# A change to a kernel

A Trainium2 kernel in raw Bass. Each change is traced through the code before it is run; then its result is given, and at the end why.

## The inputs

From the reference program:

~~~python
D_MODEL = 2048
BATCH = 1
SEQ = 512
DEPTH = 2
N_EVEN = (DEPTH + 1) // 2
N_ODD = DEPTH // 2
RMS_EPS = 1e-6
DA_HEADS = 8
DA_QK_DIM = 64
DA_V_DIM = 2 * DA_QK_DIM
DA_WIDTH = DA_HEADS * DA_V_DIM
DA_QK_WIDTH = DA_HEADS * 2 * DA_QK_DIM
DA_QBLOCK = 128
GD_HEADS = 8
GD_DK = 128
GD_DV = 128
GD_WIDTH = GD_HEADS * GD_DV
GD_QKV = 2 * GD_HEADS * GD_DK + GD_WIDTH
GD_CONV = 4
GD_CHUNK = 64
EVEN_MIX = DA_WIDTH + GD_WIDTH
EV_A_END = 2 * DA_QK_WIDTH + 2 * DA_WIDTH
EV_SPLITS = (DA_QK_WIDTH, 2 * DA_QK_WIDTH, 2 * DA_QK_WIDTH + DA_WIDTH, EV_A_END, EV_A_END + GD_QKV, EV_A_END + GD_QKV + GD_WIDTH, EV_A_END + GD_QKV + GD_WIDTH + GD_HEADS)
EVEN_IN = EV_A_END + GD_QKV + GD_WIDTH + 2 * GD_HEADS
SW_HEADS = 32
SW_KV_HEADS = 4
SW_GROUP = SW_HEADS // SW_KV_HEADS
SW_HEAD_DIM = 64
SW_WIDTH = SW_HEADS * SW_HEAD_DIM
SW_KV_WIDTH = SW_KV_HEADS * SW_HEAD_DIM
SW_WINDOW = 128
ODD_SPLITS = (SW_WIDTH, SW_WIDTH + SW_KV_WIDTH, SW_WIDTH + 2 * SW_KV_WIDTH)
def setup_inputs(seed: int = 0) -> dict:
    key = jax.random.key(seed)
    ks = jax.random.split(key, 21)
    f32 = jnp.float32
    d = D_MODEL
    def nrm(k, shape, s):
        return jax.random.normal(k, shape, f32) * s
    dt = jnp.exp(jax.random.uniform(ks[14], (N_EVEN, GD_HEADS), f32, math.log(1e-3), math.log(1e-1)))
    return {
        'x': nrm(ks[0], (BATCH, SEQ, d), 1.0),
        'c': nrm(ks[1], (BATCH, d), 1.0),
        'norm_w': 1.0 + nrm(ks[2], (DEPTH, d), 0.02),
        'ada_w': nrm(ks[3], (DEPTH, d, 3 * d), 0.5 * d ** -0.5),
        'ada_b': nrm(ks[4], (DEPTH, 3 * d), 0.02),
        'ev_w_in': nrm(ks[5], (N_EVEN, d, EVEN_IN), d ** -0.5),
        'ev_w_out': nrm(ks[6], (N_EVEN, EVEN_MIX, d), EVEN_MIX ** -0.5),
        'ev_lam_q1': nrm(ks[7], (N_EVEN, DA_QK_DIM), 0.1),
        'ev_lam_k1': nrm(ks[8], (N_EVEN, DA_QK_DIM), 0.1),
        'ev_lam_q2': nrm(ks[9], (N_EVEN, DA_QK_DIM), 0.1),
        'ev_lam_k2': nrm(ks[10], (N_EVEN, DA_QK_DIM), 0.1),
        'ev_diff_norm': 1.0 + nrm(ks[11], (N_EVEN, DA_V_DIM), 0.02),
        'ev_conv_w': nrm(ks[12], (N_EVEN, GD_CONV, GD_QKV), GD_CONV ** -0.5),
        'ev_A_log': jnp.log(jax.random.uniform(ks[13], (N_EVEN, GD_HEADS), f32, 1.0, 16.0)),
        'ev_dt_bias': dt + jnp.log(-jnp.expm1(-dt)),
        'ev_delta_norm': 1.0 + nrm(ks[15], (N_EVEN, GD_DV), 0.02),
        'od_w_in': nrm(ks[16], (N_ODD, d, ODD_IN), d ** -0.5),
        'od_w_out': nrm(ks[17], (N_ODD, SW_WIDTH, d), SW_WIDTH ** -0.5),
        'od_sinks': nrm(ks[18], (N_ODD, SW_HEADS), 0.5),
        'final_norm_w': 1.0 + nrm(ks[19], (d,), 0.02),
    }
def setup_inputs(seed=0):
    import zlib
    import numpy as np
    out = dict(_drawn_inputs(seed))
    spreads = {}
    factors = {'norm_w': 8.0,
     'ada_b': 3.316,
     'ev_lam_q1': 64.0,
     'ev_lam_k1': 64.0,
     'ev_lam_q2': 8.0,
     'ev_lam_k2': 8.0,
     'ev_diff_norm': 8.0,
     'ev_A_log': 3.03,
     'ev_delta_norm': 8.0,
     'od_sinks': 64.0,
     'final_norm_w': 8.382}
    for name, (base, spread) in spreads.items():
        noise = np.random.default_rng([zlib.crc32(name.encode()), seed]).standard_normal(out[name].shape)
        drawn = base * np.exp(spread * noise) if base else spread * noise
        out[name] = jnp.asarray(drawn.astype(out[name].dtype))
    for name, factor in factors.items():
        out[name] = (out[name] * factor).astype(out[name].dtype)
    return out
~~~

## The kernel

This version passes the check below. Parts that the changes do not touch are left out, as marked.

~~~python
from contextlib import ExitStack
import numpy as np
import concourse.bass as bass
from concourse import mybir
F32 = mybir.dt.float32
F32R = mybir.dt.float32r
ALU = mybir.AluOpType
ACT = mybir.ActivationFunctionType
AX = mybir.AxisListType.X
P = 128
D = 2048
T = 512
# ... lines 13 to 15 left out
EPS = 1e-6
# ... lines 17 to 31 left out
def constants():
    p = np.arange(P)
    c = {}
    c["ident"] = np.eye(P)
    c["ones"] = np.ones((P, P))
# ... lines 37 to 39 left out
    c["even"] = np.broadcast_to((p < CS)[:, None], (P, P))
    c["odd"] = np.broadcast_to((p >= CS)[:, None], (P, P))
    j, i = (p % CS)[:, None], np.arange(CS)[None, :]
    lev = [((i >> (l + 1)) == (j >> (l + 1))) & ((i >> l) > (j >> l)) for l in range(6)]
    c["lev"] = np.concatenate([m.astype(np.float64) for m in lev], axis=1)
    c["lev"][:, :CS] *= -1.0
    c["neg"] = np.where(i >= j, 0.0, -BIG)
    c["id64"] = (i == j)
    dist = p[:, None] + (T - P) - np.arange(T)[None, :]
    c["dist0"] = np.where(dist >= 0, dist, BIG)
    c["slope0"] = np.broadcast_to(2.0 ** (-8.0 * np.arange(1, 9) / 8), (P, 8))
    c["slope1"] = np.broadcast_to(2.0 ** (-8.0 * np.arange(1, 33) / 32), (P, 32))
    c["sel"] = (p[:, None] % 64) == 32 * np.arange(2)[None, :]
    first = np.concatenate([np.asarray(c[name], np.float32) for name, _ in CONST_PARTS], axis=1)
    w = np.arange(256)[None, :]
    d1 = p[:, None] + P - w
    band = np.where((d1 >= 0) & (d1 < P), d1, BIG)
    block0 = np.where((d1 >= 0) & (d1 < P) & (w >= P), d1, BIG)
    second = np.concatenate([block0, band, band, band], axis=1).astype(np.float32)
    sums = np.concatenate([np.asarray(c[name], np.float32) for name in ("blk", "even", "odd")], axis=1)
    return np.ascontiguousarray(first), np.ascontiguousarray(second), np.ascontiguousarray(sums)
def build(nc, t, debug=None):
    ctx = ExitStack()
    with ctx:
# ... lines 64 to 123 left out
        tmpK = sb("tmpK", [P, T], where=l0)
        tmpQ = sb("tmpQ", [P, T], where=l0)
# ... lines 126 to 130 left out
        kd = sb("kd", [P, T], where=l0)
# ... lines 132 to 136 left out
        S = sb("S", [P, P], where=l0)
# ... lines 138 to 222 left out
        tanh_ok = sem("tanh_ok")
        silu_ok = sem("silu_ok")
        sqn_ok = sem("sqn_ok")
        ssn_ok = sem("ssn_ok")
        rn_ok = sem("rn_ok")
# ... lines 228 to 237 left out
        kd_ok = sem("kd_ok")
# ... lines 239 to 308 left out
            def __init__(self, eng, s):
                self.eng, self.sem, self.base, self.it, self.per = eng, s, 0, 0, 0
                self.n = 0
            def loop(self, it, per):
                self.base, self.it, self.per, self.n = self.base + self.n, it, per, 0
            def leave(self, rounds):
                assert self.n == self.per, f"{self.sem}: {self.n} steps in the body"
                self.base, self.it, self.per, self.n = self.base + self.per * rounds, 0, 0, 0
            def __call__(self, ins):
                ins.then_inc(self.sem, 1)
                self.n += 1
                wait(self.eng, self.sem, self.it * self.per + (self.base + self.n))
        N_BA, N_L0, N_OUT0, N_KV, N_L1, N_OUT1 = 0, 1, 65, 81, 85, 117
        N_END = 133
        def w_ring(n0):
            return n0 % 2
        def half(it, m, n0):
            return it * (m // 2) + n0 // 2
        tile4 = lambda ap: ap.rearrange("p (t c) -> p t c", t=4)
        lev = lambda l: con("lev")[:, 64 * l:64 * l + 64].unsqueeze(1).to_broadcast([P, 4, 64])
# ... lines 329 to 334 stand in the diff
            return {s: left.get(s, []) + own.get(s, []) for s in {*left, *own}}
        def head_col(ap, h):
            return ap[:, :, bass.ds(h, 1)]
        block = ctx.enter_context(nc.Block())
        @block.sync
        def _(sp):
            sp.dma_start(const[:], t["consts0"]).then_inc(in_rows, 16)
            sp.dma_start(rows[0:16, 0:P], t["c"].rearrange("a (k p) -> (a k) p", p=P)).then_inc(in_rows, 16)
            sp.dma_start(rows[16:48, 0:P], t["norm_w"].rearrange("l (k p) -> (l k) p", p=P)).then_inc(in_rows, 16)
            sp.dma_start(rows[48:64, 0:P], t["final_norm_w"].rearrange("(k p) -> k p", p=P)).then_inc(in_rows, 16)
            sp.dma_start(rows[64:65, 0:P], t["ev_diff_norm"]).then_inc(in_rows, 16)
            sp.dma_start(rows[65:66, 0:P], t["ev_delta_norm"]).then_inc(in_rows, 16)
            sp.dma_start(rows[0:96, P:2 * P], t["ev_conv_w"][0].rearrange("j (k p) -> (j k) p", p=P)).then_inc(in_rows, 16)
            sp.dma_start(rows[0:96, 2 * P:3 * P], t["ada_b"].rearrange("l (k p) -> (l k) p", p=P)).then_inc(in_rows, 16)
            for i in range(2):
                sp.dma_start(x_in[i][:], t["x"][0, i * P:(i + 1) * P, :]).then_inc(in_x[i], 16)
            sp.dma_start(sums[:], t["consts2"]).then_inc(in_const, 16)
            sp.dma_start(dtb[:], t["ev_dt_bias"].partition_broadcast(P)).then_inc(in_const, 16)
            sp.dma_start(alog[:], t["ev_A_log"].partition_broadcast(P)).then_inc(in_const, 16)
            sp.dma_start(sink[:], t["od_sinks"].partition_broadcast(P)).then_inc(in_const, 16)
            for i, name in enumerate(("ev_lam_q1", "ev_lam_k1", "ev_lam_q2", "ev_lam_k2")):
                sp.dma_start(lamv[:, 64 * i:64 * i + 64], t[name].partition_broadcast(P)).then_inc(in_const, 16)
            def load_w(src, col, it, m, n0):
                wait(sp, w_lo_ok, it * (4 * m) + 4 * (n0 - 1))
                sp.dma_start(w_raw[w_ring(n0)][:].rearrange("p (k n) -> p k n", k=KC),
                             src[:, :, bass.ds(col, P)]).then_inc(in_w[w_ring(n0)], 16)
# ... lines 361 to 463 left out
        def _(pe):
# ... lines 465 to 541 left out
            def norm_sums(h, i):
                pe.wait_ge(sqn_ok, h * 2 + i + 1)
                if i == 0:
                    mm(SA0, ones, tmpK[:], start=True, stop=True).then_inc(ssn_ok, 1)
                else:
                    mm(SA1, ones, tmpQ[:], start=True, stop=True).then_inc(ssn_ok, 1)
            def g_rows(h):
                pe.wait_ge(gB_ok, h + 1)
                wait(pe, drn_ok, h)
                for i in range(TT):
                    ins = mm(TR[:, i * P:i * P + P], gB[:, i * P:i * P + P], con("tri"), start=True, stop=True)
                ins.then_inc(gcb_ok, 1)
            def kk_products(h):
                pe.wait_ge(qkn_ok, h * 2 + 2)
                for i in range(TT):
                    for r in range(2):
                        c = slice(i * P + 64 * r, i * P + 64 * r + 64)
                        mm(SA0[R[r], 64 * i:64 * i + 64], ck[:, c], ck[:, c], start=True, stop=True)
                for i in range(TT):
                    for r in range(2):
                        c = slice(i * P + 64 * r, i * P + 64 * r + 64)
                        ins = mm(SA0[R[r], 256 + 64 * i:256 + 64 * i + 64], ck[:, c], cq[:, c], start=True, stop=True)
                ins.then_inc(kk_ok, 1)
            def k_tokens(h):
                for i in range(TT):
                    ins = nc.tensor.transpose(SA1[:, i * P:i * P + P], ck[:, i * P:i * P + P], ident)
                ins.then_inc(ktr_ok, 1)
            def v_tokens(h):
                pe.wait_ge(silu_ok, h * 5 + 3)
                pe.wait_ge(egc_ok, h + 1)
                for i in range(TT):
                    ins = nc.tensor.transpose(TR[:, i * P:i * P + P], cv[:, i * P:i * P + P], ident)
                ins.then_inc(vtr_ok, 1)
# ... lines 575 to 583 left out
            def inverse_first(h):
                ready = settle(h + 1)
                pe.wait_ge(xt0_ok, ready)
                pe.wait_ge(kd_ok, h + 1)
                blocks(SA1, lambda r, i, c: XX[R[r], 1, c], lambda r, i, c: con("id64", R[r])).then_inc(x1_ok, 1)
            def inverse_y(h, l):
                ready = settle(h + 1)
                pe.wait_ge(ct_ok[l], ready)
                blocks(SA0, lambda r, i, c: CT[R[r], i, :], lambda r, i, c: XX[R[r], 0, c]).then_inc(y_ok, 1)
            def inverse_z(h, l):
                ready = settle(h + 1)
                pe.wait_ge(yev_ok[l], ready)
                if l < 5:
                    blocks(SA1, lambda r, i, c: XX[R[r], 1, c], lambda r, i, c: Y[R[r], c])
                blocks(SA1[:, 256:512], lambda r, i, c: Y[R[r], c], lambda r, i, c: XX[R[r], 1, c]).then_inc(z_ok, 1)
            def solve_u(h):
                ready = settle(h + 1)
                pe.wait_ge(xfin_ok, ready)
                pe.wait_ge(vt_ok, h + 1)
                pe.wait_ge(yev_ok[5], h + 1)
                for i in range(TT):
                    for r in range(2):
                        ins = mm(SA0[R[r], i * P:i * P + P], XX[R[r], 1, 64 * i:64 * i + 64],
                                 cv[R[r], i * P:i * P + P], start=True, stop=True)
                ins.then_inc(U_ok, 1)
            def solve_w(h):
                for r, dst in ((0, SA1), (1, TR)):
                    for i in range(TT):
                        ins = mm(dst[:, 64 * i:64 * i + 64], ck[R[r], i * P:i * P + P],
                                 XX[R[r], 1, 64 * i:64 * i + 64], start=True, stop=True)
                    ins.then_inc(W_ok, 1)
            def scan_a(h, c):
                i, r = c // 2, c % 2
                if c == 0:
                    pe.wait_ge(wt_ok, h * 2 + 2)
                pe.wait_ge(S_ok, h * 8 + c + 1)
                mm(GW[R[r], 0:P], WT[:, i, r, :], S[:], start=True, stop=True).then_inc(ws_ok, 1)
            def scan_b(h, c):
                i, r = c // 2, c % 2
                cc = slice(c * CS, c * CS + CS)
                if c == 0:
                    wait(pe, gy_ok, h)
                pe.wait_ge(vn_ok, h * 8 + c + 1)
                mm(GO[:, cc], S[:], qg[:, cc], start=True, stop=False)
                ins = mm(GO[:, cc], vnew[R[r], :], qkd[R[r], i, :], start=False, stop=True)
                if c < 7:
                    ins = mm(GW[:, P:2 * P], kd[R[r], i * P:i * P + P], vnew[R[r], :], start=True, stop=True)
                ins.then_inc(so_ok, 1)
# ... lines 632 to 635 left out
            def av_tokens(h):
                pe.wait_ge(raw_in, h * 4 + 4)
                pe.wait_ge(wt_ok, h * 2 + 2)
                for i in range(TT):
                    ins = nc.tensor.transpose(TR[:, i * P:i * P + P], raw[:, 3 + i * P:3 + i * P + P], ident)
                ins.then_inc(avt_ok, 1)
            def scores(h, b):
# ... lines 643 to 649 left out
                for m, dst in ((0, SA0), (1, SA1)):
                    mm(dst[:, 0:E], aq[R[m], b * P:b * P + P], ak[R[m], 0:E], start=True, stop=True).then_inc(sc_ok, 1)
# ... lines 652 to 672 left out
            def ada_stage(h, i):
                pe.wait_ge(ada_used, h * 32 + 16 * (i + 1))
                if i == 0:
                    if isinstance(h, int):
                        pe.wait_ge(gates_ok, 2)
                    else:
                        pe.wait_ge(dy_ok, h)
                else:
                    pe.wait_ge(ada_out, h * 2 + 1)
                for j in range(4):
                    ins = mm(OA[:, j:j + 1], ada_acc[:, j * P:j * P + P], ones[:, 0:1], start=True, stop=True)
                ins.then_inc(ada_sum, 1)
            def tail_stages(h):
                st = {}
                for c in range(2, 8):
                    st.setdefault(3 * (c - 2), []).append(lambda c=c: scan_a(h, c))
                    st.setdefault(3 * (c - 2) + 2, []).append(lambda c=c: scan_b(h, c))
                for b in range(TT):
                    st.setdefault(4 * b, []).append(lambda b=b: scores(h, b))
                    st.setdefault(4 * b + 4, []).append(lambda b=b: turn(h, b))
                st.setdefault(19, []).append(lambda: values(h))
                st.setdefault(20, []).append(lambda: rule_sums(h))
# ... lines 695 to 709 stand in the diff
                if before is not None:
                    for s, fs in tail_stages(before).items():
                        st[s] = fs + st.get(s, [])
                else:
                    st.update({8: [gates_turn], 12: [gates_sums]})
                for s in range(NC0 * SLOTS):
                    for f in st.get(s, []):
                        f()
                    c, free = s // SLOTS, None
                    if s % SLOTS == 0:
                        free = ((raw_in, h * 4), (silu_ok, h * 5), (raw_in, h * 4 + 1), (raw_in, h * 4 + 2),
                                (raw_in, h * 4 + 3), (silu_ok, h * 5 + 4), (aqk_ok, h * 2 + 1), (aqk_ok, h * 2 + 2))[c]
                        if isinstance(h, int) and c < 2:
                            free = (None, (ba_sb, 1))[c]
                    if not (isinstance(h, int) and c == 0):
                        proj_slot(N_L0 + c, 8, h, s % SLOTS, free)
            head(0)
            with pe.Fori(0, NH0 - 1) as hd:
                head(pe.snap(hd + 1), hd)
            tail = tail_stages(NH0 - 1)
# ... lines 730 to 732 left out
            def out_chunks(i, n0, base, first, last, osq_, lead=None):
                for c in range(2):
                    free = ((raw_in, 4 * NH0), (silu_ok, 5 * NH0))[c] if first else (res_ok, i * 2 + (base + c - 1))
# ... lines 736 to 802 left out
            def group_stages(g):
                st = {}
                for u in range(GH):
                    st.setdefault(8 * u + 8, []).append(lambda u=u: scores1(g, u))
                    st.setdefault(8 * u + 13, []).append(lambda u=u: turn1(g, u))
                for w in range(4):
                    st.setdefault(16 * w + 22, []).append(lambda w=w: values1(g, w))
# ... lines 810 to 856 left out
        def _(act):
# ... lines 858 to 867 left out
            f(silu_c[:], cols[:, 0:KC], ACT.Tanh, scale=0.5).then_inc(tanh_c, 1)
            for b in range(1, 16, 2):
                i, q = b // 4, b % 4
                act.wait_ge(xT_up, b + 1)
                dst = res[:].rearrange("p (k t) -> p k t", k=KC)[:, 4 * q:4 * q + 4, i * P:i * P + P]
                f(dst, bank[b % 4].rearrange("p (k t) -> p k t", k=4), ACT.Copy).then_inc(xT_a, 1)
# ... lines 874 to 880 left out
            def rstd(dst, source, scale, bias=EPS, offset=0.0):
                step(f(dst, source, ACT.Ln, scale=scale, bias=bias))
                return f(dst, dst, ACT.Exp, scale=-0.5, bias=offset)
            def affine(k, A, B, buf, base):
                act.wait_ge(hn_ok, base + k + 1)
                step(f(buf, buf, ACT.Identity, scale=A, bias=B))
                f(mov_hi[:, k * T:k * T + T], buf, ACT.Copy).then_inc(hi_ok, 1)
            act.wait_ge(ss_k, KC)
            rstd(rstd0[:], TR, 1.0 / D).then_inc(rstd_ok, 1)
            act.wait_ge(gsteps, 1)
            f(small[:, 8:10], small[:, 8:10], ACT.Exp)
            f(small[:, 16:24], alog[:], ACT.Exp).then_inc(gsteps_a, 1)
# ... lines 893 to 906 left out
            def gates_a():
                act.wait_ge(gsteps, 2)
                f(g_tmp[0][:], ba_t[:, :, 0:8], ACT.Tanh, scale=0.5)
                step(f(g_tmp[1][:], g_tmp[1][:], ACT.Exp))
                f(g_tmp[1][:], g_tmp[1][:], ACT.Ln, bias=1.0).then_inc(gsteps_a, 1)
            def gates_b():
                act.wait_ge(gsteps, 3)
                for dst in (c_kg, c_kd):
                    step(f(dst[:], dst[:], ACT.Exp))
                f(egl[:].rearrange("p a t h -> p (a t h)"), OA[:, 64:128], ACT.Exp).then_inc(gsteps_a, 1)
            def to_raw(h, i):
                c = (0, 1, 2, 6)[i]
                n0 = N_L0 + c
                act.wait_ge(proj, h * 8 + (n0 + 1))
                if i > 0:
                    act.wait_ge(conv_ok, h * 3 + i)
                f(raw[:, 3:3 + T], PJ[w_ring(n0)], ACT.Copy).then_inc(raw_in, 1)
            def conv_tanh(h, i):
                act.wait_ge(conv_ok, h * 3 + i + 1)
                f((tmpK, tmpQ, kd)[i][:], (ck, cq, cv)[i][:], ACT.Tanh, scale=0.5).then_inc(tanh_ok, 1)
            def conv_square(h, i):
                act.wait_ge(silu_ok, h * 5 + i + 1)
                f((tmpK, tmpQ)[i][:], (ck, cq)[i][:], ACT.Square).then_inc(sqn_ok, 1)
            def z_tanh(h, c):
                n0 = N_L0 + c
                act.wait_ge(proj, h * 8 + (n0 + 1))
                act.wait_ge(*((kk_ok, h + 1) if c == 3 else (silu_ok, h * 5 + 4)))
                f(cq[:], PJ[w_ring(n0)], ACT.Tanh, scale=0.5).then_inc(tanh_ok, 1)
            def aqk_out(h, i):
                n0 = N_L0 + 4 + i
                act.wait_ge(proj, h * 8 + (n0 + 1))
                f((aq, ak)[i][:], PJ[w_ring(n0)], ACT.Copy, scale=(0.125, 1.0)[i]).then_inc(aqk_ok, 1)
# ... lines 939 to 945 stand in the diff
                f(gB[:], TR, ACT.Exp).then_inc(egc_ok, 1)
            def v_copy(h):
                act.wait_ge(vtr_ok, h + 1)
                f(cv[:], TR, ACT.Copy).then_inc(vt_ok, 1)
            def y_copy(h, l):
                act.wait_ge(y_ok, h * 5 + l)
                f(Y[:], SA0[:, 0:256], ACT.Copy).then_inc(yev_ok[l], 1)
            def w_copy(h):
                for r, src in ((0, SA1), (1, TR)):
                    act.wait_ge(W_ok, h * 2 + r + 1)
                    f(WT[:, :, r, :], tile4(src[:, 0:256]), ACT.Copy).then_inc(wt_ok, 1)
            def vtok_copy(h):
                act.wait_ge(avt_ok, h + 1)
                f(vtok[:], tile4(TR), ACT.Copy).then_inc(vtok_ok, 1)
            def exps(h, b):
                E = P * (b + 1)
                for m in range(2):
                    act.wait_ge(da_m, h * 8 + (2 * b + m + 1))
                    f(pa[m][:, 0:E], pa[m][:, 0:E], ACT.Exp, scale=-1.0, bias=stat[:, m:m + 1],
                      accum_out=stat[:, 2 + m:3 + m]).then_inc(da_p, 1)
# ... lines 966 to 971 left out
                f(tA[:], GO, ACT.Square).then_inc(gsq_ok, 1)
            def rule_rstd(h):
                act.wait_ge(gss_ok, h + 1)
                rstd(tA[:], TR, 1.0 / P).then_inc(grn_ok, 1)
            def att_square(h):
                act.wait_ge(pv_ok, h + 1)
                f(pa[1][:], OA, ACT.Square).then_inc(dsq_ok, 1)
            def att_rstd(h):
                act.wait_ge(dss_ok, h + 1)
                rstd(pa[1][:], TR, 1.0 / P, small[:, LEPS:LEPS + 1]).then_inc(drn_ok, 1)
            def tail_stages(h):
                st = {}
                for b in range(TT):
                    st.setdefault(4 * b + 1, []).append(lambda b=b: exps(h, b))
                    st.setdefault(4 * b + 4, []).append(lambda b=b: turn_copy(h, b))
                st.setdefault(18, []).append(lambda: rule_square(h))
                st.setdefault(19, []).append(lambda: att_square(h))
                st.setdefault(20, []).append(lambda: rule_rstd(h))
                st.setdefault(23, []).append(lambda: att_rstd(h))
                return st
# ... lines 992 to 1004 stand in the diff
                if before is not None:
                    for s, fs in tail_stages(before).items():
                        st[s] = fs + st.get(s, [])
                else:
                    st[10].append(gates_a)
                    st[14] = [gates_b]
                for s in range(NC0 * SLOTS):
                    for g in st.get(s, []):
                        g()
# ... lines 1014 to 1020 stand in the diff
                head(act.snap(hd + 1), hd)
            step.leave(NH0 - 1)
            tail = tail_stages(NH0 - 1)
            for s in sorted(tail):
                for g in tail[s]:
                    g()
            def split_y(base, ready, count):
                act.wait_ge(ready, count)
                for k in range(KC):
                    f(mov_hi[:, k * T:k * T + T], res[:, k * T:k * T + T], ACT.Copy).then_inc(hi_ok, 1)
            split_y(KC, dy_ok, NH0)
            def out_chunks(i, n0, base, osq_, last_n=False, after=None):
                for c in range(2):
                    for q in range(4):
                        if not (last_n and c == 1):
                            split_hi(n0 + c + 1, 2, i, q)
                    act.wait_ge(res_ok, i * 2 + (base + c + 1))
                    wait(act, oss_ok, i * 2 + (base + c - 1))
                    f(osq_[c][:], res[:, bass.ds(i * (2 * T) + c * T, T)], ACT.Square).then_inc(osq_ok, 1)
                    if after is not None:
# ... lines 1041 to 1046 left out
            rstd(rstd1[:], TR, 1.0 / D).then_inc(rstd_ok, 1)
# ... lines 1048 to 1058 left out
            def z1_tanh(g, w):
# ... lines 1060 to 1063 left out
                f(u1[:], PJ[w_ring(n0)], ACT.Tanh, scale=0.5).then_inc(th1_ok, 1)
            def q1_copy(g, w):
                n0 = N_L1 + 2 * w
                act.wait_ge(proj, g * 8 + (n0 + 1))
                f(q1[:, w * T:w * T + T], PJ[w_ring(n0)], ACT.Copy, scale=0.125).then_inc(q1_ok, 1)
            def exps1(g, u):
                act.wait_ge(m1_ok, g * GH + u + 1)
                for n in range(4):
                    f(pr[u % 2][:, n * 256:n * 256 + 256], pr[u % 2][:, n * 256:n * 256 + 256], ACT.Exp,
                      scale=-1.0, bias=st1[:, n:n + 1], accum_out=st1[:, 4 + n:5 + n])
                f(st1[:, 8:12], st1[:, 0:4], ACT.Exp, bias=st1[:, 16:17]).then_inc(p1_ok, 1)
# ... lines 1075 to 1080 left out
            def group_stages(g):
                st = {}
                for u in range(GH):
                    st.setdefault(8 * u + 9, []).append(lambda u=u: exps1(g, u))
                    st.setdefault(8 * u + 13, []).append(lambda u=u: turn1_copy(g, u))
# ... lines 1086 to 1106 left out
            def final_scale(i, c):
                if not (isinstance(i, int) and i == 0):
                    wait(act, ftr_ok, i * 2 + (c - 1))
                f(scaled[c][:], res[:, bass.ds(i * (2 * T) + c * T, T)], ACT.Copy,
                  scale=cols[:, bass.ds(i * 2 + (C_FIN + c), 1)]).then_inc(fsc_ok, 1)
# ... lines 1112 to 1116 left out
            step(f(xr2[0][0:1, :], TR[0:1, :], ACT.Ln, scale=1.0 / D, bias=EPS))
            f(xr2[0][0:1, :], xr2[0][0:1, :], ACT.Exp, scale=-0.5).then_inc(frow_ok, 1)
        @block.vector
        def _(dve):
# ... lines 1121 to 1145 left out
            for b in range(0, 16, 2):
                i, q = b // 4, b % 4
                dve.wait_ge(xT_up, b + 1)
                dst = res[:].rearrange("p (k t) -> p k t", k=KC)[:, 4 * q:4 * q + 4, i * P:i * P + P]
                V.tensor_copy(dst, bank[b % 4].rearrange("p (k t) -> p k t", k=4)).then_inc(xT_v, 1)
# ... lines 1151 to 1194 left out
            step(V.tensor_scalar(sm(LEPS), sm(LEPS), EPS, None, ALU.mult))
# ... lines 1196 to 1224 left out
            def conv(h, i):
                c = (8, 0, 16)[i]
                dst = (ck, cq, cv)[i]
                dve.wait_ge(raw_in, h * 4 + i + 1)
                tap = lambda j: conv_w[:, bass.ds(h + (24 * j + c), 1)]
                step(V.tensor_scalar(dst[:], raw[:, 0:T], tap(0), None, ALU.mult))
                for j in (1, 2):
                    step(V.scalar_tensor_tensor(out=dst[:], in0=raw[:, j:j + T], scalar=tap(j), in1=dst[:],
                                                op0=ALU.mult, op1=ALU.add))
                V.scalar_tensor_tensor(out=dst[:], in0=raw[:, 3:3 + T], scalar=tap(3), in1=dst[:],
                                       op0=ALU.mult, op1=ALU.add).then_inc(conv_ok, 1)
            def conv_silu(h, i):
                dst, u = (ck, cq, cv)[i], (tmpK, tmpQ, kd)[i]
                dve.wait_ge(tanh_ok, h * 5 + i + 1)
                V.scalar_tensor_tensor(out=dst[:], in0=u[:], scalar=1.0, in1=dst[:], op0=ALU.add, op1=ALU.mult)\
                    .then_inc(silu_ok, 1)
            def z_silu(h, c):
                dve.wait_ge(tanh_ok, h * 5 + (4 if c == 3 else 5))
                off = (NH0 if c == 3 else 0) * T
                if isinstance(h, int) and c == 3:
                    dve.wait_ge(spilled, 16)
                V.scalar_tensor_tensor(out=res[:, bass.ds(h * T + off, T)], in0=cq[:], scalar=1.0, in1=PJ[w_ring(N_L0 + c)],
                                       op0=ALU.add, op1=ALU.mult).then_inc(silu_ok, 1)
# ... lines 1248 to 1250 left out
            def norm_mul(h):
                for i, (dst, n) in enumerate(((ck, tmpK), (cq, tmpQ))):
                    dve.wait_ge(rn_ok, h * 2 + i + 1)
                    V.tensor_tensor(dst[:], dst[:], n[:], ALU.mult).then_inc(qkn_ok, 1)
            def decay_exponents(h):
                dve.wait_ge(gcb_ok, h + 1)
                rows_ = TR.rearrange("p (t r c) -> p t r c", t=4, r=2)
                for r in range(2):
                    ins = V.tensor_tensor(dec[R[r]], rows_[R[r], :, r, :],
                                          head_col(gc, h)[R[r]].to_broadcast([64, 4, 64]), ALU.subtract)
                    if r == 1:
                        step(ins)
                V.tensor_tensor(dec[:], dec[:], con("neg").unsqueeze(1).to_broadcast([P, 4, 64]), ALU.add).then_inc(dT_ok, 1)
            def q_decay(h):
                dve.wait_ge(egc_ok, h + 1)
                if not isinstance(h, int):
                    dve.wait_ge(so_ok, h * 8)
                V.tensor_tensor(qg[:], cq[:], gB[:], ALU.mult).then_inc(qg_ok, 1)
            def kk_decay(h):
                dve.wait_ge(kk_ok, h + 1)
                dve.wait_ge(dec_ok, h + 1)
                V.tensor_tensor(qkd[:], tile4(SA0[:, 256:512]), dec[:], ALU.mult)
                step(V.tensor_tensor(MT[:], tile4(SA0[:, 0:256]), dec[:], ALU.mult))
                V.tensor_tensor(MT[:], MT[:], head_col(beta, h).to_broadcast([P, 4, 64]), ALU.mult).then_inc(kk_out, 1)
# ... lines 1275 to 1280 stand in the diff
            def inverse_start(h):
                dve.wait_ge(kk_out, h + 1)
                step(V.tensor_tensor(CT[:], MT[:], lev(0), ALU.mult))
                V.tensor_tensor(tile4(XT_), CT[:], con("id64").unsqueeze(1).to_broadcast([P, 4, 64]), ALU.add)\
                    .then_inc(xt0_ok, 1)
                dve.wait_ge(x1_ok, h + 1)
                V.tensor_copy(X_, SA1[:, 0:256])
                V.tensor_tensor(CT[:], MT[:], lev(1), ALU.mult).then_inc(ct_ok[1], 1)
            def inverse_level(h, l):
                dve.wait_ge(z_ok, h * 5 + l)
                if l < 5:
                    both = XX[:].rearrange("p a c -> p (a c)")
                    V.tensor_tensor(both, both, SA1, ALU.subtract)
                    V.tensor_tensor(CT[:], MT[:], lev(l + 1), ALU.mult).then_inc(ct_ok[l + 1], 1)
                else:
                    V.tensor_tensor(XT_, XT_, SA1[:, 256:512], ALU.subtract).then_inc(xfin_ok, 1)
            def u_scaled(h):
                dve.wait_ge(U_ok, h + 1)
                V.tensor_tensor(tile4(bU[:]), tile4(SA0), head_col(hbeta, h).to_broadcast([P, 4, P]), ALU.mult).then_inc(bU_ok, 1)
                V.memset(S[:], 0.0).then_inc(S_ok, 1)
            def new_values(h, c):
                i, r = c // 2, c % 2
                dve.wait_ge(ws_ok, h * 8 + c + 1)
                if c == 0:
                    dve.wait_ge(bU_ok, h + 1)
                V.scalar_tensor_tensor(out=vnew[R[r], :], in0=GW[R[r], 0:P],
                                       scalar=nbeta[:].rearrange("p t h -> p (t h)")[R[r], bass.ds(h + 8 * i, 1)],
                                       in1=bU[R[r], i * P:i * P + P], op0=ALU.mult, op1=ALU.add).then_inc(vn_ok, 1)
            def new_state(h, c):
                i, r = c // 2, c % 2
                dve.wait_ge(so_ok, h * 8 + c + 1)
                V.scalar_tensor_tensor(out=S[:], in0=S[:],
                                       scalar=egl[:].rearrange("p a t h -> p (a t h)")[:, bass.ds(h + 8 * (4 * r + i), 1)],
                                       in1=GW[:, P:2 * P], op0=ALU.mult, op1=ALU.add).then_inc(S_ok, 1)
# ... lines 1315 to 1319 left out
            def biased(h, b):
                E = P * (b + 1)
                for m, src in ((0, SA0), (1, SA1)):
# ... lines 1323 to 1325 left out
                    V.scalar_tensor_tensor(out=pa[m][:, 0:E], in0=con("dist0")[:, T - E:T],
                                           scalar=con("slope0")[:, bass.ds(h, 1)], in1=src[:, 0:E],
# ... lines 1328 to 1332 left out
                E = P * (b + 1)
                dve.wait_ge(da_p, h * 8 + (2 * b + 2))
                step(V.reciprocal(stat[:, 4:6], stat[:, 2:4]))
                step(V.tensor_tensor(stat[:, 6:8], stat[:, 4:6], small[:, LAMA:LAMB + 1], ALU.mult))
                step(V.tensor_scalar(pa[0][:, 0:E], pa[0][:, 0:E], stat[:, 6:7], None, ALU.mult))
                V.scalar_tensor_tensor(out=pa[0][:, 0:E], in0=pa[1][:, 0:E], scalar=stat[:, 7:8], in1=pa[0][:, 0:E],
                                       op0=ALU.mult, op1=ALU.add).then_inc(da_a, 1)
            def tail_stages(h):
                st = {}
                for c in range(2, 8):
                    st.setdefault(3 * (c - 2), []).append(lambda c=c: new_values(h, c))
                    if c < 7:
                        st.setdefault(3 * (c - 2) + 2, []).append(lambda c=c: new_state(h, c))
                for b in range(TT):
                    st.setdefault(4 * b, []).append(lambda b=b: biased(h, b))
                    st.setdefault(4 * b + 3, []).append(lambda b=b: combine(h, b))
                st.setdefault(21, []).append(lambda: gated(h, GO, tA, WDN, NH0, grn_ok, gy_ok))
                st.setdefault(23, []).append(lambda: gated(h, OA, pa[1], WSUB, 0, drn_ok, dy_ok))
                return st
            def head_stages(h):
# ... lines 1353 to 1366 stand in the diff
                kk = a % KC
                dve.wait_ge(in_ada[kk % 4], h * 128 + (64 * (a // KC) + 16 * (kk // 4 + 1)))
                if kk > 0:
                    dve.wait_ge(ada_used, h * 32 + a)
                else:
                    wait(dve, ada_sum, h * 2 + a // KC)
                ada_tile(kk)
            def ada_finish(h, i):
                dve.wait_ge(ada_sum, h * 2 + (1 + i))
                c = bass.ds(h * 8 + (32 + 4 * i), 4)
                V.tensor_tensor(mod[:, c], OA[:, 0:4], ada_b[:, c], ALU.add).then_inc(ada_out, 1)
            def head(h, before=None):
                st = head_stages(h)
                if before is not None:
                    for s, fs in tail_stages(before).items():
                        st[s] = fs + st.get(s, [])
                else:
                    st.update({9: [gates_a], 11: [gates_b], 13: [gates_c], 15: [gates_d]})
                for s in range(NC0 * SLOTS):
                    for g in st.get(s, []):
# ... lines 1387 to 1394 left out
                z_silu(h, 7)
# ... lines 1396 to 1471 left out
            def group_stages(g):
                st = {12: [lambda: v_group(g)]}
                for u in range(GH):
                    st.setdefault(8 * u + 8, []).append(lambda u=u: biased1(g, u))
                    st.setdefault(8 * u + 11, []).append(lambda u=u: normalize1(g, u))
                for w in range(4):
                    st.setdefault(16 * w + 22, []).append(lambda w=w: gated1(g, w))
# ... lines 1479 to 1523 left out
def kernel(**inputs):
# ... lines 1525 to 1527 left out
    arrays = {name: np.ascontiguousarray(inputs[name]) for name in _INS}
# ... lines 1529 to 1534 left out
~~~

## The check

Each version is built for the chip and then run in the instruction-level simulator with its race detector on. The run must end, and the outputs must be finite and agree with the reference within bounds. A version can fail by a data race, a semaphore race, a deadlock, NaN or inf, wrong values, a read of memory that it has not written, or a refusal by the build. The simulator fills memory that was never written with NaN and refuses most reads of bytes that still belong to an earlier tile. The race detector takes semaphore waits and drains, with what follows from them, as order. Queue order serves between TensorE's matmuls and transposes, except in the row-tile case below; on another engine it does not order a compute instruction's write after an earlier compute instruction's read, whatever the distance. It also counts as data races, when nothing orders them, two engines on one PSUM bank and 32-partition quadrant, reads included; two matmuls from different row tiles of one tiling mode into one bank and quadrant; and two Pool instructions in which different Q7 cores both read or both write the same 16 partitions, the cores being counted from each operand's start partition. A wait on an engine's compute instruction covers its earlier compute instructions. Most reads of SBUF or PSUM bytes last written under another tensor's name are refused, padding included.

## Change 1, to the kernel above

~~~diff
--- before.py
+++ after.py
@@ -329,6 +329,7 @@
         R = [slice(0, 64), slice(64, 128)]
         WSUB, WDN, LAMA, LAMB, LEPS, LAM = 0, 1, 2, 3, 4, 5
         C_NORM, C_FIN, C_DIFF, C_DELTA = 16, 48, 64, 65
+        I0 = 29
         def merged(own, before):
             left = {s - 8 * SLOTS: fs for s, fs in before.items() if s >= 8 * SLOTS}
             own = {s: fs for s, fs in own.items() if s < 8 * SLOTS}
@@ -695,15 +696,15 @@
                 st.setdefault(23, []).append(lambda: attention_sums(h))
                 return st
             def head_stages(h):
-                st = {25: [lambda: norm_sums(h, 0), lambda: norm_sums(h, 1)], 27: [lambda: g_rows(h)],
-                      29: [lambda: kk_products(h), lambda: k_tokens(h), lambda: v_tokens(h)],
-                      31: [lambda: inverse_first(h)], 32: [lambda: ada_stage(h, 0)],
-                      53: [lambda: solve_u(h), lambda: solve_w(h)],
-                      55: [lambda: scan_a(h, 0)], 57: [lambda: scan_b(h, 0), lambda: av_tokens(h)],
+                st = {20: [lambda: norm_sums(h, 0)], 21: [lambda: norm_sums(h, 1)], 25: [lambda: g_rows(h)],
+                      26: [lambda: kk_products(h), lambda: k_tokens(h)], 28: [lambda: v_tokens(h)],
+                      I0: [lambda: inverse_first(h)], 32: [lambda: ada_stage(h, 0)],
+                      I0 + 22: [lambda: solve_u(h), lambda: solve_w(h)],
+                      I0 + 24: [lambda: scan_a(h, 0)], 57: [lambda: scan_b(h, 0), lambda: av_tokens(h)],
                       59: [lambda: scan_a(h, 1)], 61: [lambda: scan_b(h, 1)], 63: [lambda: ada_stage(h, 1)]}
                 for l in range(1, 6):
-                    st.setdefault(33 + 4 * (l - 1), []).append(lambda l=l: inverse_y(h, l))
-                    st.setdefault(35 + 4 * (l - 1), []).append(lambda l=l: inverse_z(h, l))
+                    st.setdefault(I0 + 2 + 4 * (l - 1), []).append(lambda l=l: inverse_y(h, l))
+                    st.setdefault(I0 + 4 + 4 * (l - 1), []).append(lambda l=l: inverse_z(h, l))
                 return st
             def head(h, before=None):
                 st = head_stages(h)
@@ -939,7 +940,9 @@
             def norms(h):
                 for i, (dst, src) in enumerate(((tmpK, SA0), (tmpQ, SA1))):
                     act.wait_ge(ssn_ok, h * 2 + i + 1)
-                    rstd(dst[:], src, 1.0, 4 * EPS, offset=(0.0, -0.5 * float(np.log(P)))[i]).then_inc(rn_ok, 1)
+                    step(f(dst[:], src, ACT.Ln, bias=4 * EPS))
+                for i, dst in enumerate((tmpK, tmpQ)):
+                    f(dst[:], dst[:], ACT.Exp, scale=-0.5, bias=(0.0, -0.5 * float(np.log(P)))[i]).then_inc(rn_ok, 1)
             def decays(h):
                 act.wait_ge(dT_ok, h + 1)
                 f(dec[:], dec[:], ACT.Exp).then_inc(dec_ok, 1)
@@ -992,13 +995,12 @@
             def head_stages(h):
                 st = {8: [lambda: to_raw(h, 0)], 10: [lambda: conv_tanh(h, 0)], 11: [lambda: conv_square(h, 0)],
                       16: [lambda: to_raw(h, 1)], 18: [lambda: conv_tanh(h, 1)], 19: [lambda: conv_square(h, 1)],
-                      24: [lambda: to_raw(h, 2)], 25: [lambda: norms(h)], 26: [lambda: conv_tanh(h, 2)],
-                      27: [lambda: decays(h)],
-                      29: [lambda: v_copy(h)], 32: [lambda: z_tanh(h, 3)],
+                      22: [lambda: norms(h)], 24: [lambda: to_raw(h, 2)], 26: [lambda: decays(h), lambda: conv_tanh(h, 2)],
+                      28: [lambda: v_copy(h)], 32: [lambda: z_tanh(h, 3)],
                       40: [lambda: aqk_out(h, 0)], 48: [lambda: aqk_out(h, 1)],
-                      53: [lambda: w_copy(h)], 56: [lambda: to_raw(h, 3)], 57: [lambda: vtok_copy(h)]}
+                      I0 + 22: [lambda: w_copy(h)], 56: [lambda: to_raw(h, 3)], 57: [lambda: vtok_copy(h)]}
                 for l in range(1, 6):
-                    st.setdefault(33 + 4 * (l - 1), []).append(lambda l=l: y_copy(h, l))
+                    st.setdefault(I0 + 2 + 4 * (l - 1), []).append(lambda l=l: y_copy(h, l))
                 return st
             def head(h, before=None):
                 st = head_stages(h)
@@ -1014,7 +1016,7 @@
                     if s % 2 == 0:
                         split_hi(N_L0 + s // SLOTS + 1, 8, h, s % SLOTS // 2)
                 z_tanh(h, 7)
-            A_HEAD0, A_HEAD = 2, 4
+            A_HEAD = 4
             head(0)
             with act.Fori(0, NH0 - 1) as hd:
                 step.loop(hd, A_HEAD)
@@ -1275,6 +1277,7 @@
             def k_scaled(h):
                 dve.wait_ge(ktr_ok, h + 1)
                 V.tensor_tensor(tile4(ck[:]), tile4(SA1), head_col(c_kg, h).to_broadcast([P, 4, P]), ALU.mult)
+                dve.wait_ge(silu_ok, h * 5 + 3)
                 V.tensor_tensor(tile4(kd[:]), tile4(SA1), head_col(c_kd, h).to_broadcast([P, 4, P]), ALU.mult)\
                     .then_inc(kd_ok, 1)
             X_, XT_ = XX[:, 0, :], XX[:, 1, :]
@@ -1353,14 +1356,14 @@
                 st = {8: [lambda: conv(h, 0)], 10: [lambda: conv_silu(h, 0)],
                       16: [lambda: conv(h, 1)], 18: [lambda: conv_silu(h, 1)],
                       22: [lambda: spread_g(h)],
-                      24: [lambda: conv(h, 2)], 25: [lambda: norm_mul(h)], 26: [lambda: conv_silu(h, 2)],
-                      27: [lambda: decay_exponents(h)], 28: [lambda: q_decay(h)],
-                      29: [lambda: kk_decay(h), lambda: k_scaled(h)], 31: [lambda: inverse_start(h)],
-                      32: [lambda: z_silu(h, 3)], 53: [lambda: u_scaled(h)],
-                      55: [lambda: new_values(h, 0)], 57: [lambda: new_state(h, 0)],
+                      24: [lambda: conv(h, 2), lambda: norm_mul(h)],
+                      26: [lambda: decay_exponents(h), lambda: kk_decay(h), lambda: conv_silu(h, 2)],
+                      27: [lambda: k_scaled(h), lambda: q_decay(h)], I0: [lambda: inverse_start(h)],
+                      32: [lambda: z_silu(h, 3)], I0 + 22: [lambda: u_scaled(h)],
+                      I0 + 24: [lambda: new_values(h, 0)], 57: [lambda: new_state(h, 0)],
                       59: [lambda: new_values(h, 1)], 61: [lambda: new_state(h, 1)]}
                 for l in range(1, 6):
-                    st.setdefault(35 + 4 * (l - 1), []).append(lambda l=l: inverse_level(h, l))
+                    st.setdefault(I0 + 4 + 4 * (l - 1), []).append(lambda l=l: inverse_level(h, l))
                 return st
             def ada_slot(h, s):
                 a = s // 2
~~~

### Trace

1. Hunks in order.
- `I0 = 29`: new slot constant.
- PE `head_stages`: `norm_sums` 20/21 (SA0, SA1), `g_rows` 25 (TR), `kk_products` and `k_tokens` 26, `v_tokens` 28, `inverse_first` 29, `inverse_y` 31 to 47, `inverse_z` 33 to 49, solves 51, `scan_a(h,0)` 53.
- ACT `norms`: two stepped Ln, then two Exp (tmpK, tmpQ, `rn_ok`).
- ACT `head_stages`: `norms` 22, `to_raw(2)` 24, `decays` then `conv_tanh(2)` 26, `v_copy` 28, `y_copy` 31 to 47, `w_copy` 51.
- `A_HEAD0` dropped.
- `k_scaled`: new `silu_ok` wait before the kd write.
- DVE `head_stages`: 24 `conv(2)`, `norm_mul`; 26 `decay_exponents`, `kk_decay`, `conv_silu(2)`; 27 `k_scaled`, `q_decay`; 29 `inverse_start`; levels 33 to 49; 51 `u_scaled`; 53 `new_values(0)`.

2. Slot arithmetic. `free` has 8 entries and slots run to 63, so SLOTS is 8, and chunk c ends at slot 8c+7. Keys 29, 51 and 53 collide with no literal key. The loop slots 31+4k and 33+4k end at 47 and 49, below the solves at 51.

3. Step count on ACT. The old `norms` called `rstd` twice, one `step` each. The new one has two `step(f(..., ACT.Ln, ...))`. A loop trip also holds `rule_rstd` and `att_rstd`, one step each: 2+1+1 = 4 = `A_HEAD`, so the assert in `leave` holds. `A_HEAD0` appears in no other printed line; uses in left-out lines cannot be checked.

4. `norms` data. Ln writes tmpK after `ssn_ok >= 2h+1`, which follows the matmul that read tmpK. The second step waits for the Ln on tmpQ and covers the earlier one, so both Exp read finished data. The dropped `scale=1.0` leaves a call of the same form as `f(g_tmp[1][:], ..., ACT.Ln, bias=1.0)`, whose formula also needs unit scale. The Exp biases equal the old offsets. `rn_ok` still rises for tmpK, then tmpQ: 1, 2 at h=0, and 15, 16 at h=7.

5. Does `norm_sums(h,0)` at slot 20 write SA0 while `biased(h-1,3)` (DVE slot 12) still reads it? Its own wait, `sqn_ok >= 2h+1`, reaches back only to DVE slot 10. But `scan_b(h-1,7)` stands at PE slot 3*5+2 = 17 and waits `vn_ok >= (h-1)*8+8`. That increment comes from `new_values(h-1,7)` at DVE slot 15, which covers slot 12. For h=1 the value is 8, for h=7 it is 56. SA1 at slot 21 is covered the same way. The banks used by `turn` and by the head-0 gate stages on PE are left out.

6. SA0 and SA1 onward. ACT reads both in `norms`. Then `rn_ok` releases `norm_mul`, whose second `qkn_ok` (2h+2) releases `kk_products` and, behind it, `k_tokens`. `inverse_first` writes SA1 after `kd_ok >= h+1`, the last SA1 read of `k_scaled`. `inverse_y(h,1)` writes SA0 after `ct_ok[1]`, incremented at DVE 29, later than `kk_decay`. `inverse_z(h,1)` follows `yev_ok[1]`, hence `y_ok`, hence `ct_ok[1]`, which covers `tensor_copy(X_, SA1[:, 0:256])`. The later levels chain through `z_ok` and `ct_ok[l+1]` with their relative order kept.

7. TR. `g_rows` waits `drn_ok >= h`, from `att_rstd(h-1)` at ACT 23, which covers `rule_rstd` at 20. DVE reads TR after `gcb_ok`; ACT reads it in `decays` after `dT_ok`, which covers both DVE reads, so the two never share the bank. `v_tokens` waits `egc_ok >= h+1`, `v_copy` waits `vtr_ok`, and `solve_w` sits behind `vt_ok` in `solve_u`. Each handover has its wait.

8. kd. `conv_tanh(h,2)` writes it, `conv_silu(h,2)` reads it at DVE 26, and `k_scaled` overwrites it at 27. `ktr_ok` comes from PE slot 26 and does not cover that read, and DVE queue order would not count. The new line `dve.wait_ge(silu_ok, h * 5 + 3)` names exactly that instruction: per head the increments are `conv_silu` 0, 1, 2, then `z_silu` 3 and 7, giving 3, 8, ... 38. All come from DVE, and the fourth is issued after this wait, so only one increment can meet it. The earlier reader `scan_b(h-1,6)` is covered by `new_state(h-1,6)` waiting `so_ok`, ahead of `conv_ok >= 3h+3`.

9. cq. `q_decay` now reads cq at the end of slot 27. Can `z_tanh(h,3)` at ACT 32 overwrite it first? Its `kk_ok` wait does not cover that read. ACT slot 31 runs `y_copy(h,1)`, which waits `y_ok >= 5h+1`; that matmul waited `ct_ok[1]`, incremented at DVE 29, after `q_decay`. The `proj` wait for chunk 3 gives a second path through `xt0_ok` at PE 29. On the write side, `norm_mul` writes cq at DVE 24 and the `step(ins)` inside `decay_exponents` covers it before `q_decay` reads. The body of `settle` is left out.

10. Other moved accesses. `k_scaled` writes ck after `ktr_ok`, which covers `kk_products` too. `kk_decay` writes qkd after `kk_ok`, later on PE than `scan_b(h-1,7)`, and reads dec after `dec_ok`. `q_decay` reads gB after `egc_ok` and writes qg after `so_ok >= 8h`. `inverse_start` waits `kk_out`. cv passes from `conv(2)` through `conv_ok`, `tanh_ok >= 5h+3`, `silu_ok >= 5h+3` and `vtr_ok`; `tanh_ok` keeps its order 0, 1, 2, z3, z7. WT, bU and S at slot 51 follow `W_ok` and `U_ok`, and GW at 53 follows `S_ok >= 8h+1`.

11. Cycles, for h=1. PE 20 needs ACT 11, PE 21 needs ACT 19. ACT 22 needs PE 21. ACT 24 needs chunk 2, finished at PE 23. DVE 24 needs ACT 24 (`raw_in` 7) and ACT 22. PE 25 needs DVE 22 and ACT 23. PE 26 needs DVE 24. In slot 26, `decay_exponents` needs PE 25, `decays` needs `decay_exponents`, `kk_decay` needs `decays` and PE 26, `conv_tanh(2)` needs DVE 24, and `conv_silu(2)` needs `conv_tanh(2)`. That is a chain. PE 28 needs slot 26 only. At 29 `xt0_ok` is incremented before DVE waits `x1_ok`. `z_tanh(3)` at 32 needs PE 31, whose `ct_ok[1]` comes from DVE 29. The `free` waits at 32, 40, 48 and 56 point to ACT 24, DVE 32, ACT 40 and ACT 48. `aqk_out` at 40 and 48 lies between `y_copy` calls that depend on no later slot. The waits inside `split_hi` and `proj_slot` are left out.

12. Operands and space. No tensor is added, and each instruction keeps its engine and memory. Every semaphore keeps its count per head, so the tail after head 7 meets the same values.

13. Weighing. No printed line shows a race, a cycle or a changed value. The riskiest accesses are the kd overwrite in `k_scaled`, closed by `dve.wait_ge(silu_ok, h * 5 + 3)`, and the SA0 write at slot 20, closed by the `vn_ok` wait in `scan_b(h-1,7)`. The remaining risk lies in the left-out banks of `turn` and the gate stages, where a race would be the first fault. The version is expected to pass.

Verdict before the run: it passes the check (chance of passing: 85 in 100).

### Result

The version passed the check.

## Why change 1 passed

A near version failed with a data race:

~~~text
RaceCondition: Single-core race (core 0)
WRITE(kd) without proper synchronization with prior op READ(kd) which is DVE instruction #143, but this WRITE is only synchronized with DVE instructions through #141.
Prior Instruction I-7237 : DVE TensorScalarPtr wait:S[tanh_ok]>=3 out=[dt.float32@cv_set:[[512, 128], [1, 512]]] in=[dt.float32@kd_set:[[512, 128], [1, 512]], 1, dt.float32@cv_set:[[512, 128], [1, 512]]] op0=AluOpType.add reverse0=False op1=AluOpType.mult reverse1=False apply_transpose=False is_tensor_scalar_addr=False is_scalar_tensor_tensor=True is_tensor_tensor_scan=False negate_second_output=False  update:S[silu_ok]++1
[cut]
~~~

From that version to this one:

~~~diff
--- before.py
+++ after.py
@@ -1278,4 +1278,5 @@
                 dve.wait_ge(ktr_ok, h + 1)
                 V.tensor_tensor(tile4(ck[:]), tile4(SA1), head_col(c_kg, h).to_broadcast([P, 4, P]), ALU.mult)
+                dve.wait_ge(silu_ok, h * 5 + 3)
                 V.tensor_tensor(tile4(kd[:]), tile4(SA1), head_col(c_kd, h).to_broadcast([P, 4, P]), ALU.mult)\
                     .then_inc(kd_ok, 1)
~~~

The change holds because DVE's overwrite of `kd` waits for DVE's own earlier read of it. `conv_tanh(h, 2)` uses `kd` as scratch, `conv_silu(h, 2)` reads it, and `k_scaled` then writes `tile4(kd[:])`. Before the change, `step(ins)` in `decay_exponents` and the `step` in `kk_decay` stood between that read and that write. Now `conv_silu(h, 2)` is the last stage listed for slot 26 and `k_scaled` opens slot 27. Its `ktr_ok` wait reaches DVE only as far as `norm_mul`.

The rule comes from the check's description and the message: off TensorE, queue order does not order a compute instruction's write after an earlier compute instruction's read, and only semaphore waits and drains, with what follows from them, count.

The near version lacks `dve.wait_ge(silu_ok, h * 5 + 3)`. Its prior instruction, I-7237, DVE #143, waits `tanh_ok>=3`, reads `kd`, writes `cv` and increments `silu_ok`: this is `conv_silu(0, 2)`. The write is cut from the message. The `kd` line of `k_scaled` is the next printed write to `kd` after that read, and the one line that differs stands directly before it. #141 is likely the stepped `MT` multiply in `kk_decay`, two instructions before the read. The added wait asks for the third of five `silu_ok` increments per head (3 at h=0, 38 at h=7), which is that read's completion. Behaviour on a chip, with or without the line: not run.

The trace in hindsight. Step 8 decided it, with the right buffer, wait and counts. One false statement stands in step 11: "`aqk_out` at 40 and 48 lies between `y_copy` calls". The copies sit at 31, 35, 39, 43 and 47, so only 40 lies between two; 48 follows the last and precedes `w_copy` at 51. No cycle results. Steps 3, 5, 9 and 11 rested partly on left-out lines: uses of `A_HEAD0`, the banks of `turn` and the gate stages, `settle`, `split_hi`, `proj_slot`. The pass settles these for the build and the simulator: no refusal, race or deadlock arose there.

To carry over. When a raw Bass change reorders stages on DVE, list each buffer that DVE reads and later overwrites, and find the semaphore wait between the two in the new order. A `step` that covered the pair may now stand before the read.
